# A change to a kernel

A Trainium2 kernel in raw Bass. Each change is traced through the code before it is run; then its result is given, and at the end why.

## The inputs

From the reference program:

~~~python
D_MODEL = 1024
BATCH = 1
SEQ = 512
DEPTH = 1
CHUNK = 64
N_LEFT_CHUNKS = 8
BAND = (N_LEFT_CHUNKS + 1) * CHUNK
A_HEADS = 8
A_HEAD_DIM = 64
A_WIDTH = A_HEADS * A_HEAD_DIM
REL_CLIP = 256
B_HEADS = 8
B_HEAD_DIM = 64
B_WIDTH = B_HEADS * B_HEAD_DIM
IDX_HEADS = 8
IDX_DIM = 32
TOPK_MAX = 256
Q_BLOCK = 128
ROPE_THETA = 500000.0
ROT_DIM_B = B_HEAD_DIM // 4
ROT_DIM_IDX = IDX_DIM // 4
EPS = 1e-6
NEG = -1e30
SPLIT_SIZES = (
    A_WIDTH, A_WIDTH, A_WIDTH, A_WIDTH,
    B_WIDTH, B_HEAD_DIM, B_HEAD_DIM, B_WIDTH,
    IDX_HEADS * IDX_DIM, IDX_DIM, IDX_HEADS,
    D_MODEL, D_MODEL,
)
IN_WIDTH = sum(SPLIT_SIZES)
DEPTH_2 = 2
N_MIXERS = 2
N_A_LAYERS = (DEPTH_2 + 1) // 2
N_B_LAYERS = DEPTH_2 // 2
HG_HEADS = 6
HG_KDIM = 128
HG_VDIM = 128
HG_CHUNK = 64
HG_F = HG_HEADS * HG_KDIM
HG_V = HG_HEADS * HG_VDIM
MLA_HEADS = 6
MLA_Q_LORA = 384
MLA_KV_LORA = 256
MLA_NOPE = 128
MLA_ROPE = 64
MLA_QK = MLA_NOPE + MLA_ROPE
MLA_VDIM = 128
ROPE_THETA_2 = 10000.0
MIX_W = 768
def setup_inputs(seed=0):
    out = dict(first_inputs(seed))
    for name, value in second_inputs(seed + 1).items():
        if name != "x":
            out[name + "_2"] = value
    return out
def setup_inputs(seed=0):
    import zlib
    import numpy as np
    out = dict(_drawn_inputs(seed))
    spreads = {}
    factors = {'norm_gain': 3.452,
     'b_merge': 8.0,
     'rel_bias': 5.569,
     'mix_norm_g_2': 3.402,
     'ffn_norm_g_2': 2.84,
     'mem_norm_g_2': 8.0,
     'mem_q_norm_g_2': 8.0,
     'mem_k_norm_g_2': 8.0,
     'conv_b_2': 2.913,
     'hg_lb_logits_2': 2.902,
     'hg_out_norm_g_2': 4.622,
     'mla_qa_norm_g_2': 8.0,
     'mla_kva_norm_g_2': 8.0,
     'mla_q_norm_g_2': 8.0,
     'mla_k_norm_g_2': 8.0}
    for name, (base, spread) in spreads.items():
        noise = np.random.default_rng([zlib.crc32(name.encode()), seed]).standard_normal(out[name].shape)
        drawn = base * np.exp(spread * noise) if base else spread * noise
        out[name] = __import__('jax').numpy.asarray(drawn.astype(out[name].dtype))
    for name, factor in factors.items():
        out[name] = (out[name] * factor).astype(out[name].dtype)
    return out
~~~

## The kernel

This version passes the check below. Parts that the changes do not touch are left out, as marked.

~~~python
from contextlib import ExitStack
import numpy as np
import concourse.bass as bass
from concourse import mybir
F32 = mybir.dt.float32
F32R = mybir.dt.float32r
I32 = mybir.dt.int32
I8 = mybir.dt.int8
ALU = mybir.AluOpType
ACT = mybir.ActivationFunctionType
P = 128
TOK = 512
NT = TOK // P
D = 1024
KD = D // P
CHUNK = 64
EPS = 1e-6
NEG = -1e30
TAKEN = -3e38
BARRED = -1e38
TOPK = 128
DH = 64
NHEAD = 8
IDXH = 8
IDXD = 32
MEM = 256
HG = 6
LEVELS = [64, 32, 16, 8, 4, 2, 1]
MLH = 6
FF = 22
RING = 4
SPLIT = 2
SLAB = 1024
COLS = {}
def _col(name, n):
    COLS[name] = (sum(c for _, c in COLS.values()), n)
# ... lines 37 to 41 left out
NCOL = sum(c for _, c in COLS.values())
class Job:
    def __init__(self, slabs, banks, kts, empties):
        self.slabs, self.banks, self.kts, self.empties = slabs, banks, kts, empties
        self.done = slabs[-1] + 1
# ... lines 47 to 49 left out
    def add(name, nslab, nbank, kts, who):
        nonlocal n, u
        jobs[name] = Job(list(range(n, n + nslab)), list(range(u, u + nbank)), kts, who)
        n += nslab
        u += nbank
        for _ in range(nbank):
            count[who] += 1
            emptied.append((who, count[who]))
# ... lines 58 to 90 left out
    def ffn(l):
        for k in range(KD):
            add(f"wo{l}{k}", 1, 1, KD, "dve")
        for k in range(FF):
            add(f"ua{l}_{k}", 1, 1, KD, "dve")
            add(f"ub{l}_{k}", 1, 1, KD, "dve")
        for k in range(KD):
            add(f"dn{l}{k}", 3, 1, FF, "dve")
# ... lines 99 to 114 left out
    ffn(1)
    return jobs, emptied, n
JOBS, EMPTIED, NSLAB = plan_stream()
XLB = {0: 0, 1: KD, 3: 3 * KD, 4: 4 * KD, 5: 5 * KD, 6: 6 * KD}
def plan_heads():
    plan, idx = {}, 0
    for names, parts in (([f"mk{l}{k}" for l in range(2) for k in range(2)], 1),
                         ([f"ho{h}" for h in range(HG)], 1), (["qm00", "qm01"], 1), (["cq"], 3), (["ckv"], 2),
                         (["qm10", "qm11"], 1), ([f"qn{h}" for h in range(MLH)], 2),
                         ([f"kn{h}" for h in range(MLH)], 2)):
        for name in names:
            plan[name] = (len(plan), list(range(idx, idx + parts)))
            idx += parts
    return plan
HEADS = plan_heads()
XTB = XLB
_t1 = 6.28125
_t2 = float(np.round((2 * np.pi - _t1) * 2 ** 20) / 2 ** 20)
TURN = (_t1, _t2, float(2 * np.pi - _t1 - _t2))
HALFTURN = 3.1415925
ROUND = 12582912.0
def build(nc, stream, xt_in, memt_in, pars, convp, consts, rope_tabs, toep, masks8, resets, cz_in, pos_in, out):
    with ExitStack() as ctx:
        BASE = 16512
        KB = 1024
        def at(name, shape, kb, dt=F32):
            return nc.alloc_sbuf_tensor_at(name, shape, dt, offset=BASE + int(kb * KB))
        def bank(name):
            return ctx.enter_context(nc.psum_tensor(name, [P, TOK], F32))
        def sem(name):
            return ctx.enter_context(nc.semaphore(name))
        X = at("X", [P, KD, TOK], 0)
        XH = at("XH", [P, KD, TOK], 16, F32R)
        XL = at("XL", [P, KD, TOK], 32, F32R)
        RAW = at("RAW", [P, RING, SLAB], 48)
        WH = at("WH", [P, SPLIT, SLAB], 64, F32R)
        WL = at("WL", [P, SPLIT, SLAB], 72, F32R)
        CONST = at("CONST", [P, 7, P], 80)
        IDENT, ONES, BONES, ROTB, ROTI, ROTM, CHB = (CONST[:, i, :] for i in range(7))
        CZ = at("CZ", [P, TOK], 84)
        PAR = at("PAR", [P, NCOL], 86)
        LBC = at("LBC", [P, 6 * HG], 87)
        CW = at("CW", [P, 2, FF, 8], 88)
        SB = at("SB", [P, 2, TOK], 90)
        PB = at("PB", [P, 3, TOK], 94)
        PT = at("PT", [P, 2, TOK], 100)
        SQ = at("SQ", [P, 2, TOK], 104)
        RS = at("RS", [P, TOK], 108)
        TMP = at("TMP", [P, 2, TOK], 110)
        ST = at("ST", [P, 32], 114)
        MX8 = at("MX8", [P, 8], 114.75)
        A0 = 115
        QA = at("QA", [P, 4, TOK], A0 + 0)
        KA = at("KA", [P, 4, TOK], A0 + 8)
        VA = at("VA", [P, NT, 512], A0 + 16)
        QB = at("QB", [P, 4, TOK], A0 + 24)
        GA = at("GA", [P, 4, TOK], A0 + 32)
        GB = at("GB", [P, 4, TOK], A0 + 40)
        TP = at("TP", [P, 2, 2, TOK], A0 + 48)
        IQ = at("IQ", [P, 2, TOK], A0 + 48)
        IK = at("IK", [P, TOK], A0 + 52)
        COSI = at("COSI", [P, TOK], A0 + 54)
        SINI = at("SINI", [P, TOK], A0 + 56)
        KBT = at("KBT", [P, TOK], A0 + 58)
        COSB = at("COSB", [P, TOK], A0 + 60)
        SINB = at("SINB", [P, TOK], A0 + 62)
        VB = at("VB", [P, NT, DH], A0 + 64)
        IW = at("IW", [P, NT, IDXH], A0 + 65)
        MB = at("MB", [P, 1152], A0 + 66)
        ZA = at("ZA", [P, KD, TOK], A0 + 71)
        YAH = at("YAH", [P, 4, TOK], A0 + 0, F32R)
        YAL = at("YAL", [P, 4, TOK], A0 + 8, F32R)
        YBL = at("YBL", [P, 4, TOK], A0 + 16, F32R)
        YBH = at("YBH", [P, 4, TOK], A0 + 24, F32R)
        MH = at("MH", [P, KD, TOK], A0 + 32, F32R)
        ML = at("ML", [P, KD, TOK], A0 + 48, F32R)
        MRAW = at("MRAW", [P, KD, MEM], A0 + 0)
        MKT = [at(f"MKT{l}", [P, 2, MEM], A0 + 84 + 4 * l) for l in range(2)]
        MVT = [at(f"MVT{l}", [P, 2, MEM], A0 + 86 + 4 * l) for l in range(2)]
        YH = at("YH", [P, KD, TOK], A0 + 0, F32R)
        YL = at("YL", [P, KD, TOK], A0 + 16, F32R)
        HK = at("HK", [P, HG, TOK], A0 + 0)
        HB = at("HB", [P, HG, TOK], A0 + 16)
        HQ = at("HQ", [P, HG, TOK], A0 + 32)
        HV = at("HV", [P, NT, HG * P], A0 + 44)
        HGT = at("HGT", [P, HG, TOK], A0 + 56)
        QM = at("QM", [P, 2, TOK], A0 + 68)
        MSK = at("MSK", [P, 8, P], A0 + 72, I8)
        MSKI = at("MSKI", [P, 8, P], A0 + 76, I32)
        AX = at("AX", [P, 6, P], A0 + 73)
        QX = at("QX", [P, TOK], A0 + 76)
        KX = at("KX", [P, TOK], A0 + 78)
        KX2 = at("KX2", [P, 3, P], A0 + 80)
        RESET = at("RESET", [P, TOK], A0 + 82)
        GH = at("GH", [P, FF, TOK], A0 + 0, F32R)
        GL = at("GL", [P, FF, TOK], A0 + 44, F32R)
        YH1 = at("YH1", [P, KD, TOK], A0 + 0, F32R)
        YL1 = at("YL1", [P, KD, TOK], A0 + 16, F32R)
        QN = at("QN", [P, MLH, TOK], A0 + 0)
        KN = at("KN", [P, MLH, TOK], A0 + 16)
        QR = at("QR", [P, 3, TOK], A0 + 32)
        KR = at("KR", [P, 3, TOK], A0 + 38)
        MV = at("MV", [P, NT, MLH * P], A0 + 44)
        CQH = at("CQH", [P, 3, TOK], A0 + 44, F32R)
        CQL = at("CQL", [P, 3, TOK], A0 + 50, F32R)
        QM1 = at("QM1", [P, 2, TOK], A0 + 56)
        CQ = at("CQ", [P, 3, TOK], A0 + 60)
        CKV = at("CKV", [P, 2, TOK], A0 + 66)
        KPE = at("KPE", [P, TOK], A0 + 70)
        CKH = at("CKH", [P, 2, TOK], A0 + 72, F32R)
        CKL = at("CKL", [P, 2, TOK], A0 + 76, F32R)
        COSM = at("COSM", [P, TOK], A0 + 80)
        SINM = at("SINM", [P, TOK], A0 + 82)
        POSI = at("POSI", [P, TOK], A0 + 84, I32)
        KPR = at("KPR", [P, TOK], A0 + 60)
        HALF = [slice(0, DH), slice(DH, P)]
        RH = [RS[:, :], SB[:, 1, :]]
        DB = [bank(f"DB{i}") for i in range(4)]
        SC = [bank(f"SC{i}") for i in range(2)]
        TB = bank("TB")
        OB = bank("OB")
        RB = [TB, OB]
        def col(name, i=0):
            c = COLS[name][0] + i
            return PAR[:, c:c + 1]
        raw_in = [sem(f"raw_in{i}") for i in range(RING)]
        turn_begun = sem("turn_begun")
        hi_done = sem("hi_done")
        lo_done = sem("lo_done")
        slab_used = sem("slab_used")
        act_emptied = sem("act_emptied")
        dve_emptied = sem("dve_emptied")
# ... lines 247 to 304 left out
        def steps_a():
            for p in range(4):
                for i in range(NT):
                    for e in range(2):
                        r = slice(DH * e, DH * e + DH)
                        w = P * (i + 1)
                        h = 2 * p + e
                        yield dict(qk=[(QA[r, p, P * i:P * i + P], KA[r, p, 0:w])], w=w,
                                   bias=TP[:, p % 2, e, TOK - w:TOK],
                                   v=[VA[:, s, DH * h:DH * h + DH] for s in range(i + 1)],
                                   o=OB[r, P * i:P * i + P], first=(i == 0 and e == 0), last=(i == NT - 1 and e == 1),
                                   kind="a", grp=p)
        def steps_b():
            for p in range(4):
                for i in range(NT):
                    for e in range(2):
                        r = slice(DH * e, DH * e + DH)
                        w = P * (i + 1)
                        off = {1: 0, 2: 256, 3: 640}.get(i, 0)
                        yield dict(qk=[(QB[r, p, P * i:P * i + P], KBT[r, 0:w])], w=w,
                                   bias=CHB if i == 0 else MB[:, off:off + w],
                                   v=[VB[:, s, :] for s in range(i + 1)],
                                   o=OB[r, P * i:P * i + P], first=(i == 0 and e == 0), last=(i == NT - 1 and e == 1),
                                   kind="b", grp=p)
        def steps_m(l):
            q = QM if l == 0 else QM1
            for p in range(2):
                for i in range(NT):
                    for e in range(2):
                        r = slice(DH * e, DH * e + DH)
                        h = 2 * p + e
                        yield dict(qk=[(q[r, p, P * i:P * i + P], MKT[l][r, p, :])], w=MEM,
                                   bias=CZ[:, 0:MEM],
                                   v=[MVT[l][:, s, DH * h:DH * h + DH] for s in range(2)],
                                   o=OB[r, P * i:P * i + P], first=(i == 0 and e == 0), last=(i == NT - 1 and e == 1),
                                   kind=f"m{l}", grp=p)
        def steps_l():
            for h in range(MLH):
                r = slice(DH * (h % 2), DH * (h % 2) + DH)
                for i in range(NT):
                    w = P * (i + 1)
                    yield dict(qk=[(QN[:, h, P * i:P * i + P], KN[:, h, 0:w]),
                                   (QR[r, h // 2, P * i:P * i + P], KR[r, h // 2, 0:w])], w=w,
                               bias=CZ[:, TOK - w:TOK],
                               v=[MV[:, s, P * h:P * h + P] for s in range(i + 1)],
                               o=OB[:, P * i:P * i + P], first=(i == 0), last=(i == NT - 1),
                               kind="l", grp=h)
        segments, g, grp = {}, 0, 0
        for name, it in (("ab", list(steps_a()) + list(steps_b())), ("m0", list(steps_m(0))),
                         ("l", list(steps_l())), ("m1", list(steps_m(1)))):
# ... lines 355 to 361 left out
        def _(sp):
            for j in range(RING):
                sp.dma_start(RAW[:, j, :], stream[j]).then_inc(raw_in[j], 16)
            with sp.Fori(1, NSLAB // RING) as it:
                for j in range(RING):
                    sp.wait_ge(lo_done, it * RING + (j - RING + 1))
                    sp.dma_start(RAW[:, j, :], stream[bass.ds(it * RING + j, 1)].rearrange("o p n -> (o p) n")
                                 ).then_inc(raw_in[j], 16)
            for n in range(NSLAB // RING * RING, NSLAB):
                sp.wait_ge(lo_done, n - RING + 1)
                sp.dma_start(RAW[:, n % RING, :], stream[n]).then_inc(raw_in[n % RING], 16)
            for m in range(KD):
                sp.wait_ge(dve_emptied, EMPTIED[JOBS[f"dn1{m}"].banks[0]][1])
                sp.dma_start(out[m], X[:, m, :]).then_inc(out_done, 16)
            sp.wait_ge(out_done, 16 * KD)
        @block.gpsimd
        def _(pool):
            def split(j, n, loop, used):
                s = j % SPLIT
                pool.wait_ge(raw_in[j], 16)
                if used is not None:
                    pool.wait_ge(slab_used, used)
                pool.wait_ge(raw_in[j], loop)
                if j == 0:
                    pool.sem_inc(turn_begun, 1)
                    pool.wait_ge(raw_in[j], 16)
                nc.gpsimd.tensor_copy(WH[:, s, :], RAW[:, j, :]).then_inc(hi_done, 1)
                pool.wait_ge(hi_done, n + 1)
                nc.gpsimd.tensor_tensor(WL[:, s, :], RAW[:, j, :], WH[:, s, :].bitcast(F32),
                                        ALU.subtract).then_inc(lo_done, 1)
            for j in range(RING):
                split(j, j, 16, j - SPLIT + 1 if j >= SPLIT else None)
            with pool.Fori(1, NSLAB // RING) as it:
                for j in range(RING):
                    split(j, it * RING + j, it * 16 + 16, it * RING + (j - SPLIT + 1))
            for n in range(NSLAB // RING * RING, NSLAB):
                split(n % RING, n, n // RING * 16 + 16, n - SPLIT + 1)
        @block.tensor
        def _(pe):
            mm = nc.tensor.matmul
            def wait_empty(u):
                if u >= 4:
                    who, c = EMPTIED[u - 4]
                    pe.wait_ge(act_emptied if who == "act" else dve_emptied, c)
            def feature_job(name, hi, lo, n=TOK, xready=None):
                job = JOBS[name]
                u = job.banks[0]
                wait_empty(u)
                o = DB[u % 4][:, 0:n]
                for k in range(job.kts):
                    sl = job.slabs[k // 8]
                    s, c = sl % SPLIT, slice(P * (k % 8), P * (k % 8) + P)
                    if k % 8 == 0:
                        pe.wait_ge(lo_done, sl + 1)
                    if xready is not None:
                        pe.wait_ge(xl_done, xready + k + 1)
                    mm(o, WH[:, s, c], hi(k), start=(k == 0), stop=False)
                    mm(o, WH[:, s, c], lo(k), start=False, stop=False)
                    last = mm(o, WL[:, s, c], hi(k), start=False, stop=(k == job.kts - 1))
                    if k % 8 == 7 or k == job.kts - 1:
                        last.then_inc(slab_used, 1)
            def token_job(name, hi, lo, n, tiles=NT, xready=None):
                job = JOBS[name]
# ... lines 425 to 427 left out
                for j, sl in enumerate(job.slabs):
                    pe.wait_ge(lo_done, sl + 1)
                    s = sl % SPLIT
                    for kk in range(per):
# ... lines 432 to 434 left out
                        for t in range(tiles):
# ... lines 436 to 439 left out
                            last = mm(o, hi(k)[:, ts], WL[:, s, c], start=False, stop=(k == job.kts - 1))
                    last.then_inc(slab_used, 1)
            def xh(k):
                return XH[:, k, :]
            def xl(k):
                return XL[:, k, :]
            def norm_sum(q, n=TOK):
                for k in range(KD):
                    pe.wait_ge(sq_done, KD * q + k + 1)
                    mm(SC[0][:, 0:n], ONES, SQ[:, k % 2, 0:n], start=(k == 0), stop=(k == KD - 1)).then_inc(ss_done, 1)
            def attention(seg):
                n = len(seg)
                for k in range(n + 3):
                    if k < n:
                        s = seg[k]
                        if s["g"] >= 2:
                            pe.wait_ge(bm_done, s["g"] - 1)
                        for a, (l, r) in enumerate(s["qk"]):
                            last = mm(SC[s["g"] % 2][:, 0:s["w"]], l, r, start=(a == 0), stop=(a == len(s["qk"]) - 1))
                        last.then_inc(qk_done, 1)
                    if 2 <= k < n + 2:
                        s = seg[k - 2]
                        pe.wait_ge(nrm_done, s["g"] + 1)
                        if s["g"]:
                            pe.wait_ge(pt_done, s["g"])
                        for t in range(s["w"] // P):
                            last = nc.tensor.transpose(TB[:, P * t:P * t + P], PB[:, s["g"] % 3, P * t:P * t + P], IDENT)
                        last.then_inc(tr_done, 1)
                    if 3 <= k < n + 3:
                        s = seg[k - 3]
                        pe.wait_ge(pt_done, s["g"] + 1)
                        if s["first"] and s["group"]:
                            pe.wait_ge(o_out, s["group"])
                        nv = s["w"] // P
                        for t in range(nv):
                            last = mm(s["o"], s["v"][t], PT[:, s["g"] % 2, P * t:P * t + P], start=(t == 0), stop=(t == nv - 1))
                        last.then_inc(pv_done, 1)
            def rotate(r, mat, src, ready):
                pe.wait_ge(*ready)
                if r >= 2:
                    pe.wait_ge(roped, r - 1)
                mm(RB[r % 2][:, :], mat, src, start=True, stop=True).then_inc(rot_done, 1)
            def emptied(name):
                return act_emptied, EMPTIED[JOBS[name].banks[-1]][1]
            def head_sum(name, mats, n, rows=(slice(0, P), slice(0, P), slice(0, P))):
                q, idxs = HEADS[name]
                if q >= 2:
                    pe.wait_ge(hs_std, q - 1)
                for a, idx in enumerate(idxs):
                    pe.wait_ge(hs_sq, idx + 1)
                    mm(SC[q % 2][:, 0:n], mats[a][rows[a], :], SQ[rows[a], idx % 2, 0:n], start=(a == 0),
                       stop=(a == len(idxs) - 1)).then_inc(hs_ss, 1)
# ... lines 492 to 603 left out
            def tail(l, hi, lo, ni):
                for k in range(KD):
                    feature_job(f"wo{l}{k}", hi, lo)
                pe.drain().then_inc(arena_free, 1)
                norm_sum(ni)
                ja = JOBS[f"ua{l}_0"]
                s0, u0 = ja.slabs[0], ja.banks[0]
                d0 = EMPTIED[u0 - 4][1]
                with pe.Fori(0, FF // 2) as it:
                    for j in range(4):
                        pe.wait_ge(dve_emptied, it * 4 + (d0 + j))
                        pe.wait_ge(lo_done, it * 4 + (s0 + j + 1))
                        s = (s0 + j) % SPLIT
                        for k in range(KD):
                            c = slice(P * k, P * k + P)
                            o = DB[(u0 + j) % 4][:, :]
                            if j == 0:
                                pe.wait_ge(xl_done, XLB[ni] + k + 1)
                            mm(o, WH[:, s, c], xh(k), start=(k == 0), stop=False)
                            mm(o, WH[:, s, c], xl(k), start=False, stop=False)
                            last = mm(o, WL[:, s, c], xh(k), start=False, stop=(k == KD - 1))
                        last.then_inc(slab_used, 1)
                pe.wait_ge(g_done, FF * (l + 1))
                jd = JOBS[f"dn{l}0"]
                s0, u0 = jd.slabs[0], jd.banks[0]
                d0 = EMPTIED[u0 - 4][1]
                with pe.Fori(0, KD // 4) as it:
                    for j in range(4):
                        pe.wait_ge(dve_emptied, it * 4 + (d0 + j))
                        o = DB[(u0 + j) % 4][:, :]
                        for k in range(FF):
                            sl = s0 + 3 * j + k // 8
                            s, c = sl % SPLIT, slice(P * (k % 8), P * (k % 8) + P)
                            if k % 8 == 0:
                                pe.wait_ge(lo_done, it * 12 + (sl + 1))
                            mm(o, WH[:, s, c], GH[:, k, :], start=(k == 0), stop=False)
                            mm(o, WH[:, s, c], GL[:, k, :], start=False, stop=False)
                            last = mm(o, WL[:, s, c], GH[:, k, :], start=False, stop=(k == FF - 1))
                            if k % 8 == 7 or k == FF - 1:
                                last.then_inc(slab_used, 1)
                pe.drain().then_inc(arena_free, 1)
            tail(0, lambda j: YH[:, j, :], lambda j: YL[:, j, :], 4)
# ... lines 646 to 677 left out
            pe.wait_ge(o_out, 18)
            tail(1, lambda j: YH1[:, j, :], lambda j: YL1[:, j, :], 6)
        @block.scalar
        def _(act):
            A = nc.scalar.activation
            def job_ready(name):
                act.wait_ge(slab_used, JOBS[name].done)
            def evac(name, dst, func=ACT.Copy, t=0, width=TOK, **kw):
                job_ready(name)
                A(dst, DB[JOBS[name].banks[t] % 4][:, 0:width], func, **kw).then_inc(act_emptied, 1)
            def norm(ni, src, ready, n=TOK, halves=((0, 0),)):
                for k in range(KD):
                    ready(k)
                    if k >= 2:
                        act.wait_ge(ss_done, KD * ni + k - 1)
                    A(SQ[:, k % 2, 0:n], src(k), ACT.Square).then_inc(sq_done, 1)
                act.wait_ge(ss_done, KD * ni + KD)
                if ni >= 3:
                    act.wait_ge(hs_done, {3: HEADS["mk11"], 4: HEADS["qm01"], 5: HEADS["qm01"], 6: HEADS["kn5"]}[ni][0] + 1)
                A(RS[:, 0:n], SC[0][:, 0:n], ACT.Sqrt, scale=1.0 / D, bias=col("eps")).then_inc(std_done, 1)
                for l, base in halves:
                    for k in range(KD):
                        act.wait_ge(xt_done, base + k + 1)
                        A(XH[:, k, n * l:n * l + n], TMP[:, k % 2, 0:n], ACT.Copy).then_inc(xh_done, 1)
            def head_square(idx, src, n=TOK, rows=slice(0, P)):
                if idx >= 2:
                    act.wait_ge(hs_ss, idx - 1)
                A(SQ[rows, idx % 2, 0:n], src, ACT.Square).then_inc(hs_sq, 1)
            def head_std(name, scale, eps, n=TOK):
                q, idxs = HEADS[name]
                act.wait_ge(hs_ss, idxs[-1] + 1)
                if q >= 2:
                    act.wait_ge(hs_done, q - 1)
                A(RH[q % 2][:, 0:n], SC[q % 2][:, 0:n], ACT.Sqrt, scale=scale, bias=col("eps", eps)).then_inc(hs_std, 1)
            def attention(seg, after=None):
                n = len(seg)
                for k in range(n + 2):
                    if k < n:
                        s = seg[k]
                        g = s["g"]
                        act.wait_ge(bm_done, g + 1)
                        if g >= 3:
                            act.wait_ge(tr_done, g - 2)
                        A(PB[:, g % 3, 0:s["w"]], SB[:, g % 2, 0:s["w"]], ACT.Exp, scale=-1.0,
                          bias=ST[:, g % 4:g % 4 + 1], accum_out=ST[:, 8 + g % 4:9 + g % 4]).then_inc(exp_done, 1)
                        if after is not None:
                            after(s)
                    if k >= 2:
                        s = seg[k - 2]
                        g = s["g"]
                        act.wait_ge(tr_done, g + 1)
                        if g >= 2:
                            act.wait_ge(pv_done, g - 1)
                        A(PT[:, g % 2, 0:s["w"]], TB[:, 0:s["w"]], ACT.Copy).then_inc(pt_done, 1)
            act.dma_start(PAR[:, :], pars).then_inc(consts_in, 16)
            act.dma_start(CONST[:, :, :], consts).then_inc(consts_in, 16)
# ... lines 734 to 736 left out
            act.dma_start(CW[:, :, :, :], convp).then_inc(consts_in, 16)
            for i, t in enumerate((COSI, SINI, COSB, SINB)):
                act.dma_start(t[:, :], rope_tabs[i]).then_inc(tabs_in, 16)
            act.wait_ge(lb_e, 1)
            A(LBC[:, 0:18], LBC[:, 0:18], ACT.Exp).then_inc(lb_e, 1)
            act.wait_ge(x_in, 16 * KD)
            act.wait_ge(consts_in, 16 * 4)
            norm(0, lambda k: X[:, k, :], lambda k: None)
            job_ready("vbiw")
            for t in range(NT):
                b = DB[JOBS["vbiw"].banks[t] % 4]
                A(VB[:, t, :], b[:, 0:DH], ACT.Copy)
                A(IW[:, t, :], b[:, DH:DH + IDXH], ACT.Copy, scale=float(IDXH ** -0.5 * IDXD ** -0.5)).then_inc(act_emptied, 1)
            evac("iq0", IQ[:, 0, :])
            evac("iq1", IQ[:, 1, :])
# ... lines 752 to 781 left out
            def next_bias(s):
                if s["kind"] == "a" and s["last"] and s["grp"] < 2:
                    act.dma_start(TP[:, s["grp"], :, :], toep[s["grp"] + 2]).then_inc(toep_in[s["grp"]], 16)
            attention(segments["ab"], next_bias)
            for k in range(KD):
                if k >= 2:
                    act.wait_ge(zb_used, k - 1)
                evac(f"zb{k}", SQ[:, k % 2, :], ACT.Sigmoid, bias=col("bm1", k))
            act.wait_ge(arena_free, 1)
            act.dma_start(MRAW[:, :, :], memt_in).then_inc(mem_in, 16)
            act.wait_ge(zb_used, KD)
            act.dma_start(MSKI[:, :, :], masks8).then_inc(hg_in, 16)
            act.dma_start(RESET[:, :], resets).then_inc(hg_in, 16)
            act.wait_ge(mem_in, 16)
            norm(1, lambda k: MRAW[:, k, :], lambda k: None, MEM, ((0, XTB[1]), (1, XTB[1] + KD)))
            norm(2, lambda k: X[:, k, :], lambda k: act.wait_ge(dve_emptied, EMPTIED[JOBS[f"o1_{k}"].banks[0]][1]),
                 halves=())
            for l in range(2):
                for k in range(2):
                    evac(f"mk{l}{k}", MKT[l][:, k, :], width=MEM)
# ... lines 802 to 804 left out
            for l in range(2):
                for k in range(2):
                    act.wait_ge(act_emptied, EMPTIED[JOBS[f"mk{l}{k}"].banks[0]][1])
                    head_square(HEADS[f"mk{l}{k}"][1][0], MKT[l][:, k, :], MEM)
                    head_std(f"mk{l}{k}", 1.0 / DH, 0, MEM)
            norm(3, lambda k: X[:, k, :], lambda k: act.wait_ge(x_new, k + 1), halves=((0, XTB[3]),))
            for k in range(HG):
                job_ready(f"hf{k}")
# ... lines 813 to 818 left out
            for k in range(HG):
                act.wait_ge(act_emptied, EMPTIED[JOBS[f"hf{k}"].banks[0]][1])
                A(HB[:, k, :], HB[:, k, :], ACT.Ln, scale=LBC[:, 30 + k:31 + k], bias=LBC[:, 24 + k:25 + k]).then_inc(hf_ln, 1)
            for k in range(2):
# ... lines 823 to 825 left out
            def head_out(h):
                act.wait_ge(ho_mm, h + 1)
                A(HQ[:, h, :], OB[:, :], ACT.Copy).then_inc(ho_out, 1)
            for h in range(HG):
                for l in range(7):
# ... lines 831 to 842 left out
            head_out(HG - 1)
            act.wait_ge(act_emptied, EMPTIED[JOBS["qm01"].banks[0]][1])
            for k in range(HG):
                A(HGT[:, k, :], HGT[:, k, :], ACT.Silu).then_inc(hg_silu, 1)
# ... lines 847 to 854 left out
            attention(segments["m0"])
            def tail(l, ni):
                norm(ni, lambda k: X[:, k, :],
                     lambda k: act.wait_ge(dve_emptied, EMPTIED[JOBS[f"wo{l}{k}"].banks[0]][1]), halves=((0, XTB[ni]),))
                ja = JOBS[f"ua{l}_0"]
                s0, u0, base = ja.slabs[0], ja.banks[0], FF * l
                with act.Fori(0, FF // 2) as it:
                    for jj in range(2):
                        act.wait_ge(cv_g, it * 2 + (base + 2 * l + jj + 1))
                        for e, dst in ((0, SB), (1, PB)):
                            j = 2 * jj + e
                            w = CW[:, l, bass.ds(it * 2 + jj, 1), :].rearrange("p o c -> p (o c)")
                            act.wait_ge(slab_used, it * 4 + (s0 + j + 1))
                            A(dst[:, jj, :], DB[(u0 + j) % 4][:, :], ACT.Identity, scale=w[:, 4 * e + 2:4 * e + 3],
                              bias=w[:, 4 * e + 3:4 * e + 4]).then_inc(cv_i, 1)
                        act.wait_ge(dve_emptied, it * 4 + (EMPTIED[u0 + 2 * jj][1]))
                        A(PT[:, jj, :], SB[:, jj, :], ACT.Silu).then_inc(cv_s, 1)
            tail(0, 4)
            act.wait_ge(arena_free, 4)
            act.dma_start(POSI[:, :], pos_in.partition_broadcast(P)).then_inc(pos_ready, 16)
            norm(5, lambda k: X[:, k, :], lambda k: act.wait_ge(dve_emptied, EMPTIED[JOBS[f"dn0{k}"].banks[0]][1]),
                 halves=((0, XTB[5]),))
            for k in range(3):
                evac(f"cq{k}", CQ[:, k, :])
            for k in range(3):
                act.wait_ge(act_emptied, EMPTIED[JOBS[f"cq{k}"].banks[0]][1])
                head_square(HEADS["cq"][1][k], CQ[:, k, :]) if k < 2 else None
            for k in range(2):
                evac(f"ckv{k}", CKV[:, k, :])
            head_square(HEADS["cq"][1][2], CQ[:, 2, :])
            head_std("cq", 1.0 / 384, 0)
            act.wait_ge(act_emptied, EMPTIED[JOBS["ckv1"].banks[0]][1])
            evac("kpe", KPE[:, :])
            for k in range(2):
                head_square(HEADS["ckv"][1][k], CKV[:, k, :])
            head_std("ckv", 1.0 / 256, 0)
            for k in range(2):
                evac(f"qm1{k}", QM1[:, k, :])
            act.wait_ge(act_emptied, EMPTIED[JOBS["qm11"].banks[0]][1])
            for k in range(2):
                head_square(HEADS[f"qm1{k}"][1][0], QM1[:, k, :])
# ... lines 896 to 904 left out
            for k in range(MLH):
                evac(f"ukn{k}", KN[:, k, :])
                q, idxs = HEADS[f"qn{k}"]
                act.wait_ge(act_emptied, EMPTIED[JOBS["uqr2"].banks[0]][1])
                head_square(idxs[0], QN[:, k, :])
                head_square(idxs[1], QR[HALF[k % 2], k // 2, :], rows=HALF[k % 2])
# ... lines 911 to 914 left out
            for k in range(MLH):
                q, idxs = HEADS[f"kn{k}"]
                act.wait_ge(act_emptied, EMPTIED[JOBS["ukn5"].banks[0]][1])
                head_square(idxs[0], KN[:, k, :])
                head_square(idxs[1], KPE[HALF[0], :], rows=HALF[0])
# ... lines 920 to 924 left out
        def _(dve):
            V = nc.vector
            chain = [0]
            def link(ins):
                chain[0] += 1
                ins.then_inc(dve_chain, 1)
                dve.wait_ge(dve_chain, chain[0])
            def norm(ni, srcs):
                dve.wait_ge(std_done, ni + 1)
                n = srcs[0][0].shape[-1]
                link(V.reciprocal(RS[:, 0:n], RS[:, 0:n]))
                base = XTB[ni]
                for a in range(len(srcs) + 1):
                    if a < len(srcs):
                        src, gain, _ = srcs[a]
                        if base + a >= 2:
                            dve.wait_ge(xl_done, base + a - 1)
                        V.scalar_tensor_tensor(TMP[:, a % 2, 0:n], src, gain, RS[:, 0:n], ALU.mult, ALU.mult).then_inc(xt_done, 1)
                    if a:
                        src, _, (k, c) = srcs[a - 1]
                        dve.wait_ge(xh_done, base + a)
                        V.tensor_tensor(XL[:, k, c], TMP[:, (a - 1) % 2, 0:n], XH[:, k, c].bitcast(F32),
                                        ALU.subtract).then_inc(xl_done, 1)
            def x_norm(ni, gain):
                norm(ni, [(X[:, k, :], col(gain, k), (k, slice(0, TOK))) for k in range(KD)])
            def split_out(hi, lo, src, signal=None):
                link(V.tensor_copy(hi, src))
                last = V.tensor_tensor(lo, src, hi.bitcast(F32), ALU.subtract)
                if signal is None:
                    link(last)
                else:
                    last.then_inc(signal, 1)
            def rope(r, x, cos, sin):
                dve.wait_ge(rot_done, r + 1)
                if r:
                    dve.wait_ge(roped, r)
                link(V.tensor_tensor(TMP[:, 0, :], RB[r % 2][:, :], sin, ALU.mult))
                link(V.tensor_tensor(x, x, cos, ALU.mult))
                V.tensor_tensor(x, x, TMP[:, 0, :], ALU.add).then_inc(roped, 1)
            def add_to_x(name, k):
                j = JOBS[name]
                dve.wait_ge(slab_used, j.done)
                V.tensor_tensor(X[:, k, :], X[:, k, :], DB[j.banks[0] % 4][:, :], ALU.add).then_inc(dve_emptied, 1)
            def head_root(name, n=TOK):
                q = HEADS[name][0]
                dve.wait_ge(hs_std, q + 1)
                link(V.reciprocal(RH[q % 2][:, 0:n], RH[q % 2][:, 0:n]))
                return RH[q % 2][:, 0:n]
            def group_out(s):
                dve.wait_ge(pv_done, s["g"] + 1)
                p = s["grp"]
                if s["kind"] in "ab":
                    gate, hi, lo = (GA, YAH, YAL) if s["kind"] == "a" else (GB, YBH, YBL)
                    link(V.tensor_tensor(TMP[:, 0, :], OB[:, :], gate[:, p, :], ALU.mult))
                    split_out(hi[:, p, :], lo[:, p, :], TMP[:, 0, :], o_out)
                else:
                    hi, lo, t = {"m0": (YH, YL, 6 + p), "m1": (YH1, YL1, 6 + p), "l": (YH1, YL1, p)}[s["kind"]]
                    split_out(hi[:, t, :], lo[:, t, :], OB[:, :], o_out)
            def attention(seg):
                n = len(seg)
                for k in range(n + 4):
                    if k < n:
                        s = seg[k]
                        g = s["g"]
                        if s["kind"] == "a" and s["first"]:
                            dve.wait_ge(toep_in[s["grp"] % 2], 16 * (1 + s["grp"] // 2))
                        dve.wait_ge(qk_done, g + 1)
                        if g >= 2:
                            dve.wait_ge(exp_done, g - 1)
                        V.tensor_tensor_reduce(out=SB[:, g % 2, 0:s["w"]], in0=SC[g % 2][:, 0:s["w"]], in1=s["bias"],
                                               scale=-1.0, scalar=3.0e38, op0=ALU.add, op1=ALU.min,
                                               accum_out=ST[:, g % 4:g % 4 + 1]).then_inc(bm_done, 1)
                    if 1 <= k <= n:
                        s = seg[k - 1]
                        g = s["g"]
                        dve.wait_ge(exp_done, g + 1)
                        link(V.reciprocal(ST[:, 16 + g % 4:17 + g % 4], ST[:, 8 + g % 4:9 + g % 4]))
                        V.tensor_scalar(PB[:, g % 3, 0:s["w"]], PB[:, g % 3, 0:s["w"]], ST[:, 16 + g % 4:17 + g % 4],
                                        None, ALU.mult).then_inc(nrm_done, 1)
                    if k >= 4 and seg[k - 4]["last"]:
                        group_out(seg[k - 4])
# ... lines 1006 to 1056 left out
            for k in range(KD):
                ja, jb = JOBS[f"pa{k}"], JOBS[f"pb{k}"]
                dve.wait_ge(slab_used, ja.done)
                V.tensor_tensor(TMP[:, 0, :], DB[ja.banks[0] % 4][:, :], ZA[:, k, :], ALU.mult).then_inc(dve_emptied, 1)
                dve.wait_ge(slab_used, jb.done)
                dve.wait_ge(act_emptied, EMPTIED[JOBS[f"zb{k}"].banks[0]][1])
                V.tensor_tensor(TMP[:, 1, :], DB[jb.banks[0] % 4][:, :], SQ[:, k % 2, :], ALU.mult).then_inc(dve_emptied, 1)
                dve.wait_ge(dve_emptied, EMPTIED[jb.banks[0]][1])
                link(V.tensor_tensor(TMP[:, 0, :], TMP[:, 0, :], TMP[:, 1, :], ALU.add))
                split_out(MH[:, k, :], ML[:, k, :], TMP[:, 0, :], zb_used)
# ... lines 1067 to 1091 left out
            link(V.tensor_copy(MSK[:, :, :], MSKI[:, :, :]))
            dve.wait_ge(act_emptied, EMPTIED[JOBS["hq5"].banks[0]][1])
            for h in range(HG):
                b, q_, k_ = HB[:, h, :], HQ[:, h, :], HK[:, h, :]
# ... lines 1096 to 1120 left out
                        def v(a):
                            return a.rearrange("p (n s m) -> p n s m", s=2, m=m)
# ... lines 1123 to 1172 left out
            attention(segments["m0"])
            def tail(l, ni, gain):
                for k in range(KD):
                    add_to_x(f"wo{l}{k}", k)
                dve.wait_ge(arena_free, {0: 3, 1: 6}[l])
                x_norm(ni, gain)
                ja = JOBS[f"ua{l}_0"]
                u0, base, c0 = ja.banks[0], FF * l, chain[0]
                d0 = EMPTIED[u0][1]
                V.drain().then_inc(cv_g, 2)
                with dve.Fori(0, FF // 2) as it:
                    for jj in range(2):
                        pair = it * 2 + (base + jj)
                        for e, dst in ((0, SB), (1, PB)):
                            j = 2 * jj + e
                            y, u = dst[:, jj, :], DB[(u0 + j) % 4]
                            w = CW[:, l, bass.ds(it * 2 + jj, 1), :].rearrange("p o c -> p (o c)")
                            dve.wait_ge(cv_i, it * 4 + (2 * base + j + 1))
                            V.scalar_tensor_tensor(y[:, 1:TOK], u[:, 0:TOK - 1], w[:, 4 * e + 1:4 * e + 2], y[:, 1:TOK],
                                                   ALU.mult, ALU.add).then_inc(dve_chain, 1)
                            dve.wait_ge(dve_chain, it * 6 + (c0 + 3 * jj + e + 1))
                            V.scalar_tensor_tensor(y[:, 2:TOK], u[:, 0:TOK - 2], w[:, 4 * e:4 * e + 1], y[:, 2:TOK],
                                                   ALU.mult, ALU.add).then_inc(dve_emptied, 1)
                        dve.wait_ge(dve_emptied, it * 4 + (d0 + 2 * jj + 1))
                        dve.wait_ge(cv_s, pair + 1)
                        V.tensor_tensor(TMP[:, jj, :], PT[:, jj, :], PB[:, jj, :], ALU.mult).then_inc(cv_g, 1)
                        dve.wait_ge(cv_g, pair + (2 * l + 3))
                        gh = GH[:, bass.ds(it * 2 + jj, 1), :].rearrange("p o n -> p (o n)")
                        gl = GL[:, bass.ds(it * 2 + jj, 1), :].rearrange("p o n -> p (o n)")
                        V.tensor_copy(gh, TMP[:, jj, :]).then_inc(dve_chain, 1)
                        dve.wait_ge(dve_chain, it * 6 + (c0 + 3 * jj + 3))
                        V.tensor_tensor(gl, TMP[:, jj, :], gh.bitcast(F32), ALU.subtract).then_inc(g_done, 1)
                chain[0] = c0 + 6 * (FF // 2)
                jd = JOBS[f"dn{l}0"]
                s0, u0 = jd.slabs[0], jd.banks[0]
                with dve.Fori(0, KD // 4) as it:
                    for j in range(4):
                        dve.wait_ge(slab_used, it * 12 + (s0 + 3 * j + 3))
                        x = X[:, bass.ds(it * 4 + j, 1), :].rearrange("p o n -> p (o n)")
                        V.tensor_tensor(x, x, DB[(u0 + j) % 4][:, :], ALU.add).then_inc(dve_emptied, 1)
            tail(0, 4, "ffn0")
            x_norm(5, "mix1")
# ... lines 1215 to 1236 left out
            dve.wait_ge(hs_done, HEADS["ckv"][0] + 1)
            dve.wait_ge(act_emptied, EMPTIED[JOBS["kpe"].banks[0]][1])
            V.tensor_scalar(KPR[:, :], KPE[:, :], col("kn", 1), None, ALU.mult).then_inc(gain_done, 1)
            for k in range(2):
# ... lines 1241 to 1260 left out
def host_layout(inputs):
# ... lines 1262 to 1266 left out
    stream = np.zeros((NSLAB, P, SLAB), np.float32)
    def tiles(w):
        return w.reshape(-1, P, w.shape[1]).transpose(1, 0, 2)
    def feature(name, w):
        t = tiles(w)
        for a, n in enumerate(JOBS[name].slabs):
            part = t[:, 8 * a:8 * a + 8, :]
            stream[n, :, :part.shape[1] * P] = part.reshape(P, -1)
    def token(name, w):
        t, slabs = tiles(w), JOBS[name].slabs
        per = t.shape[1] // len(slabs)
        for a, n in enumerate(slabs):
            part = t[:, per * a:per * a + per, :]
            stream[n, :, :per * w.shape[1]] = part.reshape(P, -1)
    def c(w, k):
        return w[:, P * k:P * k + P]
# ... lines 1283 to 1329 left out
    def cols(v):
        return v.reshape(-1, P).T
# ... lines 1332 to 1334 left out
    for name, v in (("norm_gain", cols(f["norm_gain"][0])), ("final_gain", cols(f["final_norm_gain"])),
# ... lines 1336 to 1339 left out
                    ("mq0", cols(np.tile(f["mem_q_norm_g_2"][0], 2))), ("mq1", cols(np.tile(f["mem_q_norm_g_2"][1], 2))),
                    ("mk0", cols(np.tile(f["mem_k_norm_g_2"][0], 2))), ("mk1", cols(np.tile(f["mem_k_norm_g_2"][1], 2))),
# ... lines 1342 to 1345 left out
                    ("inv", cols(np.tile(inv_m, 4))),
                    ("eps", np.tile(np.array([EPS, DH * EPS, 192 * EPS], np.float32), (P, 1)))):
# ... lines 1348 to 1354 left out
    def rotation(head, rot):
        m, half = np.zeros((P, P), np.float32), rot // 2
        for b in range(0, P, head):
            for j in range(half):
                m[b + half + j, b + j] = -1.0
                m[b + j, b + half + j] = 1.0
        return m
# ... lines 1362 to 1366 left out
    def rope_table(head, rot):
        half = rot // 2
        inv = (np.float32(500000.0) ** (-np.arange(half, dtype=np.float32) / np.float32(half))).astype(np.float32)
        ang = (np.arange(TOK, dtype=np.float32)[None, :] * inv[:, None]).astype(np.float64)
        c_, s_ = np.ones((P, TOK), np.float32), np.zeros((P, TOK), np.float32)
        for b in range(0, P, head):
            for a in range(2):
                c_[b + half * a:b + half * a + half] = np.cos(ang)
                s_[b + half * a:b + half * a + half] = np.sin(ang)
        return c_, s_
# ... lines 1377 to 1384 left out
    resets = np.tile((np.arange(TOK) % P != 0).astype(np.float32), (P, 1))
# ... lines 1386 to 1388 left out
    return dict(stream=stream, xt=xt, memt=memt, pars=pars, convp=convp, consts=consts, rope=rope_tabs,
                toep=toep, masks8=masks8, resets=resets, cz=cz, pos=f["positions_2"][0].astype(np.int32))
def kernel(**inputs):
# ... lines 1392 to 1395 left out
    for name, a in host_layout(inputs).items():
        a = np.ascontiguousarray(a)
        arrays[f"in_{name}_dram"] = a
        args.append(nc.dram_tensor(f"in_{name}_dram", a.shape, mybir.dt.from_np(a.dtype), kind="ExternalInput").ap())
    out = nc.dram_tensor("out_dram", (KD, P, TOK), F32, kind="ExternalOutput").ap()
# ... lines 1401 to 1405 left out
~~~

## The check

Each version is built for the chip and then run in the instruction-level simulator with its race detector on. The run must end, and the outputs must be finite and agree with the reference within bounds. A version can fail by a data race, a semaphore race, a deadlock, NaN or inf, wrong values, a read of memory that it has not written, or a refusal by the build. The simulator fills memory that was never written with NaN and refuses most reads of bytes that still belong to an earlier tile. The race detector takes semaphore waits and drains, with what follows from them, as order. Queue order serves between TensorE's matmuls and transposes, except in the row-tile case below; on another engine it does not order a compute instruction's write after an earlier compute instruction's read, whatever the distance. It also counts as data races, when nothing orders them, two engines on one PSUM bank and 32-partition quadrant, reads included; two matmuls from different row tiles of one tiling mode into one bank and quadrant; and two Pool instructions in which different Q7 cores both read or both write the same 16 partitions, the cores being counted from each operand's start partition. A wait on an engine's compute instruction covers its earlier compute instructions. Most reads of SBUF or PSUM bytes last written under another tensor's name are refused, padding included.

## Change 1, to the kernel above

~~~diff
--- before.py
+++ after.py
@@ -115,6 +115,7 @@
     ffn(1)
     return jobs, emptied, n
 JOBS, EMPTIED, NSLAB = plan_stream()
+NSLAB = -(-(NSLAB + SPLIT) // RING) * RING
 XLB = {0: 0, 1: KD, 3: 3 * KD, 4: 4 * KD, 5: 5 * KD, 6: 6 * KD}
 def plan_heads():
     plan, idx = {}, 0
@@ -238,7 +239,6 @@
             c = COLS[name][0] + i
             return PAR[:, c:c + 1]
         raw_in = [sem(f"raw_in{i}") for i in range(RING)]
-        turn_begun = sem("turn_begun")
         hi_done = sem("hi_done")
         lo_done = sem("lo_done")
         slab_used = sem("slab_used")
@@ -367,35 +367,20 @@
                     sp.wait_ge(lo_done, it * RING + (j - RING + 1))
                     sp.dma_start(RAW[:, j, :], stream[bass.ds(it * RING + j, 1)].rearrange("o p n -> (o p) n")
                                  ).then_inc(raw_in[j], 16)
-            for n in range(NSLAB // RING * RING, NSLAB):
-                sp.wait_ge(lo_done, n - RING + 1)
-                sp.dma_start(RAW[:, n % RING, :], stream[n]).then_inc(raw_in[n % RING], 16)
             for m in range(KD):
                 sp.wait_ge(dve_emptied, EMPTIED[JOBS[f"dn1{m}"].banks[0]][1])
                 sp.dma_start(out[m], X[:, m, :]).then_inc(out_done, 16)
             sp.wait_ge(out_done, 16 * KD)
         @block.gpsimd
         def _(pool):
-            def split(j, n, loop, used):
+            def low(j, n):
                 s = j % SPLIT
-                pool.wait_ge(raw_in[j], 16)
-                if used is not None:
-                    pool.wait_ge(slab_used, used)
-                pool.wait_ge(raw_in[j], loop)
-                if j == 0:
-                    pool.sem_inc(turn_begun, 1)
-                    pool.wait_ge(raw_in[j], 16)
-                nc.gpsimd.tensor_copy(WH[:, s, :], RAW[:, j, :]).then_inc(hi_done, 1)
                 pool.wait_ge(hi_done, n + 1)
                 nc.gpsimd.tensor_tensor(WL[:, s, :], RAW[:, j, :], WH[:, s, :].bitcast(F32),
                                         ALU.subtract).then_inc(lo_done, 1)
-            for j in range(RING):
-                split(j, j, 16, j - SPLIT + 1 if j >= SPLIT else None)
-            with pool.Fori(1, NSLAB // RING) as it:
+            with pool.Fori(0, NSLAB // RING) as it:
                 for j in range(RING):
-                    split(j, it * RING + j, it * 16 + 16, it * RING + (j - SPLIT + 1))
-            for n in range(NSLAB // RING * RING, NSLAB):
-                split(n % RING, n, n // RING * 16 + 16, n - SPLIT + 1)
+                    low(j, it * RING + j)
         @block.tensor
         def _(pe):
             mm = nc.tensor.matmul
@@ -680,7 +665,18 @@
         @block.scalar
         def _(act):
             A = nc.scalar.activation
+            split_next = [0]
+            def high(n, turn=0, turns=0):
+                if n >= SPLIT:
+                    act.wait_ge(slab_used, turn * turns + (n - SPLIT + 1))
+                act.wait_ge(raw_in[n % RING], turn * (16 * turns // RING) + 16 * (n // RING + 1))
+                A(WH[:, n % SPLIT, :], RAW[:, n % RING, :], ACT.Copy).then_inc(hi_done, 1)
+            def split_past(name):
+                while split_next[0] < JOBS[name].done + SPLIT:
+                    high(split_next[0])
+                    split_next[0] += 1
             def job_ready(name):
+                split_past(name)
                 act.wait_ge(slab_used, JOBS[name].done)
             def evac(name, dst, func=ACT.Copy, t=0, width=TOK, **kw):
                 job_ready(name)
@@ -697,6 +693,8 @@
                 A(RS[:, 0:n], SC[0][:, 0:n], ACT.Sqrt, scale=1.0 / D, bias=col("eps")).then_inc(std_done, 1)
                 for l, base in halves:
                     for k in range(KD):
+                        if ni == 1 and k % 4 == 3:
+                            split_past(f"o1_{2 + 2 * l + k // 4}")
                         act.wait_ge(xt_done, base + k + 1)
                         A(XH[:, k, n * l:n * l + n], TMP[:, k % 2, 0:n], ACT.Copy).then_inc(xh_done, 1)
             def head_square(idx, src, n=TOK, rows=slice(0, P)):
@@ -737,6 +735,9 @@
             act.dma_start(CW[:, :, :, :], convp).then_inc(consts_in, 16)
             for i, t in enumerate((COSI, SINI, COSB, SINB)):
                 act.dma_start(t[:, :], rope_tabs[i]).then_inc(tabs_in, 16)
+            for n in range(SPLIT):
+                high(n)
+            split_next[0] = SPLIT
             act.wait_ge(lb_e, 1)
             A(LBC[:, 0:18], LBC[:, 0:18], ACT.Exp).then_inc(lb_e, 1)
             act.wait_ge(x_in, 16 * KD)
@@ -787,15 +788,20 @@
                 if k >= 2:
                     act.wait_ge(zb_used, k - 1)
                 evac(f"zb{k}", SQ[:, k % 2, :], ACT.Sigmoid, bias=col("bm1", k))
+                split_past(f"pb{k}")
             act.wait_ge(arena_free, 1)
             act.dma_start(MRAW[:, :, :], memt_in).then_inc(mem_in, 16)
             act.wait_ge(zb_used, KD)
             act.dma_start(MSKI[:, :, :], masks8).then_inc(hg_in, 16)
             act.dma_start(RESET[:, :], resets).then_inc(hg_in, 16)
             act.wait_ge(mem_in, 16)
+            split_past("o1_0")
+            split_past("o1_1")
             norm(1, lambda k: MRAW[:, k, :], lambda k: None, MEM, ((0, XTB[1]), (1, XTB[1] + KD)))
-            norm(2, lambda k: X[:, k, :], lambda k: act.wait_ge(dve_emptied, EMPTIED[JOBS[f"o1_{k}"].banks[0]][1]),
-                 halves=())
+            def added(name):
+                split_past(name)
+                act.wait_ge(dve_emptied, EMPTIED[JOBS[name].banks[0]][1])
+            norm(2, lambda k: X[:, k, :], lambda k: added(f"o1_{k}"), halves=())
             for l in range(2):
                 for k in range(2):
                     evac(f"mk{l}{k}", MKT[l][:, k, :], width=MEM)
@@ -855,7 +861,7 @@
             attention(segments["m0"])
             def tail(l, ni):
                 norm(ni, lambda k: X[:, k, :],
-                     lambda k: act.wait_ge(dve_emptied, EMPTIED[JOBS[f"wo{l}{k}"].banks[0]][1]), halves=((0, XTB[ni]),))
+                     lambda k: added(f"wo{l}{k}"), halves=((0, XTB[ni]),))
                 ja = JOBS[f"ua{l}_0"]
                 s0, u0, base = ja.slabs[0], ja.banks[0], FF * l
                 with act.Fori(0, FF // 2) as it:
@@ -864,11 +870,17 @@
                         for e, dst in ((0, SB), (1, PB)):
                             j = 2 * jj + e
                             w = CW[:, l, bass.ds(it * 2 + jj, 1), :].rearrange("p o c -> p (o c)")
+                            high(s0 + j + SPLIT, it, 4)
                             act.wait_ge(slab_used, it * 4 + (s0 + j + 1))
                             A(dst[:, jj, :], DB[(u0 + j) % 4][:, :], ACT.Identity, scale=w[:, 4 * e + 2:4 * e + 3],
                               bias=w[:, 4 * e + 3:4 * e + 4]).then_inc(cv_i, 1)
                         act.wait_ge(dve_emptied, it * 4 + (EMPTIED[u0 + 2 * jj][1]))
                         A(PT[:, jj, :], SB[:, jj, :], ACT.Silu).then_inc(cv_s, 1)
+                s0 = JOBS[f"dn{l}0"].slabs[0]
+                with act.Fori(0, KD // 4) as it:
+                    for j in range(12):
+                        high(s0 + j + SPLIT, it, 12)
+                split_next[0] = s0 + 3 * KD + SPLIT
             tail(0, 4)
             act.wait_ge(arena_free, 4)
             act.dma_start(POSI[:, :], pos_in.partition_broadcast(P)).then_inc(pos_ready, 16)
~~~

### Trace

1. Hunks, in diff order.
- `NSLAB` becomes the planned count plus `SPLIT`, rounded up to a multiple of `RING`.
- Semaphore `turn_begun` is removed.
- SP loses its remainder loads. Pool loses the high copy and keeps only `low`, which waits on `hi_done` and writes `WL`.
- ACT gains `high` (waits `slab_used` and `raw_in`, writes `WH`, increments `hi_done`), `split_past` and the counter `split_next`. `job_ready` calls `split_past`.
- ACT `norm` gets calls for `ni == 1`. Two highs are issued at the start. `split_past` follows each `zb`, and comes for `o1_0` and `o1_1` before norm 1.
- `added` replaces the bare `dve_emptied` waits of norm 2 and of both tails.
- The ffn loop on ACT gets one `high` per job. A new loop of 12 highs per trip covers `dn`.

2. Operands and order of the split. `A(WH[:, n % SPLIT, :], RAW[:, n % RING, :], ACT.Copy)` reads and writes SBUF on ScalarE, as the `XH` write already does with an F32R output. Can `high(n)` overwrite `WH` while slab n-2 is still read? It waits for `slab_used >= n - 1`. PE increments that after `pe.wait_ge(lo_done, sl + 1)` and its matmuls, so both Pool's read and PE's reads of slab n-2 are ordered before. Closed.

3. Pool no longer waits on `raw_in`. Its read of `RAW[:, j]` follows `pool.wait_ge(hi_done, n + 1)`, and ACT signals that only after its own `raw_in` wait of 16*(n//4+1). For n = 0 that is 16; for n = 5 it is 32 on slot 1. The next load into the slot waits for `lo_done` n+1, which follows both reads. No later DMA increment can meet the earlier wait. Closed.

4. Register arithmetic in the loops. In the ffn loop, `high(s0 + j + SPLIT, it, 4)` waits for `slab_used` of 4*it + s0+j+1 and adds 16 per trip to `raw_in`. Four slabs per trip keep both `n % 4` and `n % 2` fixed. In the `dn` loop 12 slabs per trip add 48, and 12 is a multiple of 4, so the slots hold. Apart from its `raw_in` wait, each high waits only for a job that ACT waits for next anyway, or for the use of a `dn` slab whose own high ACT has already issued. Closed, given that the loop is reached.

5. End of the stream. ACT issues highs up to the planned count plus 2, while Pool's loop runs to the rounded `NSLAB`. Do these agree? Only if the planned count is 2 modulo 4. `plan_stream` is partly left out, so this stays open and is not relied on.

6. Placement of highs by name: `while split_next[0] < JOBS[name].done + SPLIT`. After `split_past(name)` exactly two slabs past the job have been split, and no more until the next call. Previously Pool split on its own, bounded by `slab_used` and `raw_in`. The question is therefore whether ACT ever waits on PE progress that needs a slab beyond those two.

7. Take `tail(0, 4)` on ACT. It calls `norm(4, ..., lambda k: added(f"wo{l}{k}"))`, and the loop in `norm` is:
`ready(k)`; `if k >= 2: act.wait_ge(ss_done, KD * ni + k - 1)`; then the Square.
Let a be the slab of `wo00`. `add(f"wo{l}{k}", 1, 1, KD, "dve")` gives `wo0k` the slab a+k and `done` a+k+1.
- k = 0: `added` splits up to slab a+2, waits for DVE to add `wo00`, then Square 0 fills SQ slot 0.
- k = 1: splits up to a+3, waits for the add of `wo01`, then Square 1.
- k = 2: `done` is a+3, so splitting stops when `split_next` is a+5; the last slab split is a+4, that of `wo04`. ACT waits for the add of `wo02`, which arrives. It then waits for `ss_done >= 8*4 + 1 = 33`.

8. Who raises `ss_done` to 33? Only PE's `norm_sum(4)`. In PE's `tail`: `for k in range(KD): feature_job(f"wo{l}{k}", hi, lo)`, then `pe.drain().then_inc(arena_free, 1)`, then `norm_sum(ni)`. All eight `wo` jobs come first on PE's queue. `wo05` needs `pe.wait_ge(lo_done, a+6)`.

9. `lo_done` of a+6 needs Pool's `low` for slab a+5, which waits for `hi_done >= a+6`. The only increments of `hi_done` are ACT's highs, one per slab in order, and a+5 of them have been issued (slabs 0 to a+4). The high for slab a+5 comes from `added("wo03")`, at k = 3, behind the wait of step 7. The cycle is ACT (`ss_done` 33), PE (`lo_done` a+6), Pool (`hi_done` a+6), ACT.

10. Could `split_next` already be further on? Every call before the tail names a job no later than these; the lookahead is fixed at 2 and the diff adds no other call. The attention and `qm0` work before precedes `wo00` in the use of the stream. Could another engine release it? DVE adds `wo03` and `wo04` and then waits for `wo05`'s `slab_used`. The ACT queue is strict FIFO by the Trainium skill's TensorE page, so later highs cannot overtake. The cycle does not depend on timing.

11. Other places. Norm 2 with `added(f"o1_{k}")` has the same form, and the norm 1 calls depend on where PE puts `norm_sum(1)`. Those PE lines are left out, so an earlier stop of the same kind is possible. `turn_begun` may or may not be used in omitted lines; no printed line uses it after the change.

12. Forecast. The data ordering of the moved split holds: steps 2 to 4 leave no race. The certain fault is the ACT–PE–Pool cycle in the tail's norm at k = 2, where a lookahead of two slabs is shorter than the eight `wo` jobs PE runs before `norm_sum`. Anything stopping earlier in norms 1 or 2 would be a hang too, and the open count of step 5 would also end as a hang. The version should stop in a deadlock.

Verdict before the run: it deadlocks (chance of passing: 3 in 100).

### Result

The version deadlocked.

~~~text
DeadlockException: Deadlock detected!
simulate(): machine quiescent with 45 timeline(s) still parked — deadlock:
  core 0 I-11007: parked on SemWait { wait: SyncWait { sync_type: semaphore, id: 106, ant_name: Some("slab_used"), wait_mode: sem_ge_imm, wait_value: Some(111), wait_reg: None }, receive_overhead_ns: 7 }
  core 0 I-12048: parked on SemWait { wait: SyncWait { sync_type: semaphore, id: 105, ant_name: Some("lo_done"), wait_mode: sem_ge_reg, wait_value: None, wait_reg: Some("SP_tmp_165") }, receive_overhead_ns: 0 }
  core 0 I-222: parked on SemWait { wait: SyncWait { sync_type: semaphore, id: 104, ant_name: Some("hi_done"), wait_mode: sem_ge_reg, wait_value: None, wait_reg: Some("Pool_tmp_219") }, receive_overhead_ns: 35 }
  core 0 I-4409: parked on SemWait { wait: SyncWait { sync_type: semaphore, id: 105, ant_name: Some("lo_done"), wait_mode: sem_ge_imm, wait_value: Some(111), wait_reg: None }, receive_overhead_ns: 29 }
[cut]
~~~

## Trying a fix

Steps 7 to 9 found it. PE's printed `lo_done` 111 and likely DVE's `slab_used` 111 fit `wo05` with a = 105; ACT's own wait is cut off. All eight `wo` slabs must be split before norm's first `ss_done` wait; `tail` serves both layers.

~~~diff
--- before.py
+++ after.py
@@ -861,4 +861,5 @@
             attention(segments["m0"])
             def tail(l, ni):
+                split_past(f"wo{l}{KD - 1}")
                 norm(ni, lambda k: X[:, k, :],
                      lambda k: added(f"wo{l}{k}"), halves=((0, XTB[ni]),))
~~~

Besides `raw_in`, whose loads SP issues behind `lo_done`, the highs up to the slab two past `wo07` wait only for `slab_used` of `wo` jobs, which PE, Pool and DVE finish without ACT's squares, so PE reaches `norm_sum`. The start of the ffn loop stays at the same slab. The risk is a hidden stop in the left-out head sums of layer 1, or the final slab count of step 5; the printed widths suggest that the count fits. Chance of passing: 80 in 100.

The patched version passed the check.

The pass confirms the cycle and the cure, though the patched version was not run on a chip. The highs now go out ahead of the waits that need them. In both tails ACT's first Square now waits for `slab_used` of that layer's last `wo` job, `wo07` in layer 0. By the code, a call for `wo{l}{KD - 3}` would already split the slab of `wo07` and wait only for `wo05`; that was not run. The forecast's doubt about layer 1's head sums concerned left-out lines.

## Why change 1 failed

The rule comes from the code: queues run in order, and each slab needs one `high` from ACT. An engine that feeds a stream must not wait for a result that its consumer gives only after slabs not yet fed. In the starting kernel Pool split the slabs, and its queue held no wait for `ss_done`. A chip would hang too (not run): the waits are semaphores, and the Trainium skill's TensorE page calls ACT's queue strict FIFO.

The trace in hindsight. The forecast was right, and steps 7 to 9 decided it; recounted, they hold. Step 6's "exactly two" is only a minimum: `while split_next[0] < JOBS[name].done + SPLIT` does nothing when an earlier call went further. Norm 1's calls already reach two slabs past `o1_5`, which is the slab of `o1_7` if each `o1` job takes one slab (their plan is left out), so step 11's "same form" for norm 2 overlooked that head start. Step 10's "Every call before the tail names a job no later than these" leans on left-out lines, and steps 5 and 11 left doubts for the same reason. The patched version adds one call to ACT's `tail` and passes, so norms 1 and 2 and the rounded `NSLAB` did not hang, and no line still needed `turn_begun`.

To carry over. When a free-running producer is moved onto an engine that also waits on the consumer's results, count how many slabs the consumer needs before it gives the signal that engine awaits, and compare that with the slabs already fed when the engine waits, here five `wo` slabs (three named jobs and a lookahead of two) against eight.
